# A change to a kernel

A Trainium2 kernel in Tile. Each change is traced through the code before it is run; then its result is given, and at the end why.

## The inputs

From the reference program:

~~~python
D_MODEL = 1024
BATCH = 1
SEQ = 512
DEPTH = 2
N_META = 16
MIX_WIDTH = D_MODEL
ATTN_WIDTH = MIX_WIDTH // 2
CONV_WIDTH = MIX_WIDTH - ATTN_WIDTH
HEAD_DIM = 64
N_Q_HEADS = ATTN_WIDTH // HEAD_DIM
N_KV_HEADS = 2
GROUP = N_Q_HEADS // N_KV_HEADS
KV_WIDTH = N_KV_HEADS * HEAD_DIM
CONV_GROUPS = 8
CONV_K = 3
WINDOW = 128
BLOCK = 128
LEAD_PAD = BLOCK - N_META
ROPE_THETA = 500000.0
ROT_DIM = HEAD_DIM // 4
D_FF = 4 * D_MODEL
IN_WIDTH = ATTN_WIDTH + 2 * KV_WIDTH + 3 * CONV_WIDTH
EPS = 1e-6
kernel_name = 'hymba_swa_sink_shortconv_sandwich'
_drawn_inputs = setup_inputs
def setup_inputs(seed: int = 0) -> dict:
    key = jax.random.key(seed)
    ks = jax.random.split(key, 16)
    f32 = jnp.float32
    def nrm(k, shape, scale):
        return jax.random.normal(k, shape, f32) * scale
    def gain(k, shape):
        return 1.0 + 0.05 * jax.random.normal(k, shape, f32)
    return {
        'x': nrm(ks[0], (BATCH, SEQ, D_MODEL), 1.0),
        'meta_tokens': nrm(ks[1], (N_META, D_MODEL), 1.0),
        'mix_pre_g': gain(ks[2], (DEPTH, D_MODEL)),
        'w_in': nrm(ks[3], (DEPTH, D_MODEL, IN_WIDTH), D_MODEL ** -0.5),
        'conv_w': nrm(ks[4], (DEPTH, CONV_K, CONV_WIDTH), CONV_K ** -0.5),
        'sinks': nrm(ks[5], (DEPTH, N_Q_HEADS), 0.5),
        'attn_out_g': gain(ks[6], (DEPTH, ATTN_WIDTH)),
        'conv_out_g': gain(ks[7], (DEPTH, CONV_WIDTH)),
        'w_out': nrm(ks[8], (DEPTH, MIX_WIDTH, D_MODEL), MIX_WIDTH ** -0.5),
        'mix_post_g': gain(ks[9], (DEPTH, D_MODEL)),
        'mlp_pre_g': gain(ks[10], (DEPTH, D_MODEL)),
        'w_up': nrm(ks[11], (DEPTH, D_MODEL, D_FF), D_MODEL ** -0.5),
        'w_down': nrm(ks[12], (DEPTH, D_FF, D_MODEL), D_FF ** -0.5),
        'mlp_post_g': gain(ks[13], (DEPTH, D_MODEL)),
    }
def setup_inputs(seed=0):
    import zlib
    import numpy as np
    out = dict(_drawn_inputs(seed))
    spreads = {}
    factors = {'sinks': 8.0}
    for name, (base, spread) in spreads.items():
        noise = np.random.default_rng([zlib.crc32(name.encode()), seed]).standard_normal(out[name].shape)
        drawn = base * np.exp(spread * noise) if base else spread * noise
        out[name] = __import__('jax').numpy.asarray(drawn.astype(out[name].dtype))
    for name, factor in factors.items():
        out[name] = (out[name] * factor).astype(out[name].dtype)
    return out
~~~

## The kernel

This version passes the check below.

~~~python
from contextlib import ExitStack
import numpy as np
import concourse.bass as bass
from concourse import mybir
from concourse._compat import with_exitstack
F32 = mybir.dt.float32
F32R = mybir.dt.float32r
AF = mybir.ActivationFunctionType
ALU = mybir.AluOpType
P = 128
D = 1024
KT = D // P
NM = 16
L = 528
LP = 640
PAD = 112
NCH = 4
CAP, PCAP = 7, 5
NA = 5
SCORES_AT = 7
PERIODS = (2, 3, 2, 3, 2, 2, 2, 2)
EPS = 1e-6
NEG = -1.0e30
RA = (0, 272)
RB = (272, 528)
XA = (16, 272)
G_PRE, G_ATT, G_CONV, G_POST, G_MPRE, G_MPOST, G_CW, G_N = 0, 8, 12, 16, 24, 32, 40, 52
@with_exitstack
def trunk_kernel(ctx, tc, xT, gains, sinkb, sinkm, rope, masks, maskm, ident_in, w_in, w_out, w_up, w_down, outT):
    nc = tc.nc
    ACT, DVE, POOL, PE = nc.scalar, nc.vector, nc.gpsimd, nc.tensor
    ACT.preload_act_table_set("natural_log_exp_and_others")
    cp = ctx.enter_context(tc.tile_pool(name="cp", bufs=1))
    wp = ctx.enter_context(tc.tile_pool(name="wp", bufs=1))
    tp = ctx.enter_context(tc.tile_pool(name="tp", bufs=1))
    pp = ctx.enter_context(tc.tile_pool(name="pp", bufs=8, space=bass.MemoryType.PSUM))
    def bank():
        return pp.tile([P, 512], F32, tag="ps", name="ps")
    def tmp(w=272):
        return tp.tile([P, 272], F32, tag="t", name="t", bufs=8)[:, :w]
    h = cp.tile([P, KT, L], F32, name="h")
    z = cp.tile([P, KT, L], F32, name="z")
    a_hi = cp.tile([P, KT, L], F32R, name="a_hi")
    a_lo = cp.tile([P, KT, L], F32R, name="a_lo")
    f_hi = cp.tile([P, KT, L], F32R, name="f_hi")
    f_lo = cp.tile([P, KT, L], F32R, name="f_lo")
    k_hi = cp.tile([P, 2, LP], F32R, name="k_hi")
    k_lo = cp.tile([P, 2, LP], F32R, name="k_lo")
    vv = cp.tile([P, 5, 2, P], F32R, name="vv")
    gt = cp.tile([P, 2, G_N], F32, name="gt")
    sb = cp.tile([P, 2, 8], F32, name="sb")
    sm = cp.tile([64, 2, 2], F32, name="sm")
    rt = cp.tile([P, L], F32, name="rt")
    ct, st, r2, sws = z[:, 4, :], z[:, 5, :], z[:, 7, :], (z[:, 6, :], z[:, 3, :], z[:, 2, :])
    qm = cp.tile([P, 2, 64], F32R, name="qm")
    mk = cp.tile([P, 256], F32, name="mk")
    mkm = cp.tile([64, NM], F32, name="mkm")
    tx = cp.tile([P, 3, 4, L // 2], F32R, name="tx")
    ident = cp.tile([P, P], F32, name="ident")
    ones = cp.tile([P, 2, P], F32, name="ones")
    epst = cp.tile([P, 4], F32, name="epst")
    blocks = []
    for l in range(2):
        blocks += [("in", l, 512), ("in", l, 640)]
        blocks += [("in", l, P * j) for j in range(4)]
        for jp in range(2):
            for base in (1280, 1792, 768):
                blocks += [("in", l, base + 256 * jp + 128 * m) for m in range(2)]
        blocks += [("out", l, m) for m in range(8)]
        for c in range(NCH):
            if c:
                blocks += [("upx", l, (8 * c + 2 * m, n)) for m in range(4) for n in range(7)]
            else:
                blocks += [("up", l, 8 * c + m) for m in range(8)]
            blocks += [("down", l, (c, m)) for m in range(8)]
    size = lambda i: 1 if blocks[i][0] == "upx" else 2
    prepared = []
    last_load = []
    used = [0]
    done = [0]
    taken = [0]
    cap = [CAP]
    def half():
        return wp.tile([P, 4, P], F32, tag="wraw", name="wraw", bufs=5)
    def cast(raw, hi, lo):
        ACT.activation(hi, raw, AF.Copy)
        DVE.tensor_tensor(lo, raw, hi.bitcast(F32), ALU.subtract)
    pair = {}
    def prep_pair(l, m, n):
        if n == 0:
            for name, k, mm in (("A11", 0, m), ("A21", 0, m + 1), ("A22", 4, m + 1), ("A12", 4, m)):
                pair[name] = half()
                nc.sync.dma_start(pair[name], w_up[l].rearrange("(k p) m -> p k m", p=P)[:, k:k + 4, P * mm:P * mm + P])
        flat = lambda t: t.rearrange("p k m -> p (k m)")
        f = wp.tile([P, KT, P], F32R, tag="w", name="wf", bufs=2 * CAP)
        if n == 1:
            pair["S1"], pair["S2"] = (utile()[:, :512].rearrange("p (k m) -> p k m", k=4) for _ in range(2))
            DVE.tensor_tensor(pair["S1"], pair["A21"], pair["A22"], ALU.add)
            DVE.tensor_tensor(pair["S2"], pair["A11"], pair["S1"], ALU.subtract)
        if n == 2:
            pair["S3"] = pair["A21"]
            DVE.tensor_tensor(pair["S3"], pair["A21"], pair["A11"], ALU.subtract)
        if n == 6:
            pair["S4"] = pair["S2"]
            DVE.tensor_tensor(pair["S4"], pair["A12"], pair["S2"], ALU.add)
        cast(pair[("A11", "S2", "S3", "S1", "A12", "A22", "S4")[n]], f[:, 0:4, :], f[:, 4:8, :])
        prepared.append((f[:, 0:4, :], f[:, 4:8, :]))
    def prep(beside=None):
        if len(prepared) == len(blocks):
            return
        taken[0] += size(len(prepared))
        kind, l, sub = blocks[len(prepared)]
        if kind == "upx":
            return prep_pair(l, *sub)
        hi = wp.tile([P, KT, P], F32R, tag="w", name="whi", bufs=2 * CAP)
        lo = wp.tile([P, KT, P], F32R, tag="w", name="wlo", bufs=2 * CAP)
        raws = []
        for i in range(2):
            raw = half()
            raws.append(raw)
            ks = slice(4 * i, 4 * i + 4)
            dma = nc.sync.dma_start
            if kind == "out":
                col = slice(P * sub, P * sub + P)
                if i == 0:
                    for g in range(2):
                        dma(raw[g * 64:(g + 1) * 64], w_out[l, g * 256:(g + 1) * 256, col].rearrange("(j p) m -> p j m", p=64))
                else:
                    dma(raw, w_out[l, 512:1024, col].rearrange("(k p) m -> p k m", p=P))
            elif kind == "down":
                c, m = sub
                dma(raw, w_down[l, c * 1024:(c + 1) * 1024, P * m:P * m + P].rearrange("(k p) m -> p k m", p=P)[:, ks, :])
            else:
                src, off = (w_in, sub) if kind == "in" else (w_up, P * sub)
                last_load[:] = [dma(raw, src[l].rearrange("(k p) m -> p k m", p=P)[:, ks, off:off + P])]
            if beside:
                beside[2 * i]()
                cast(raw, hi[:, ks, :], lo[:, ks, :])
                beside[2 * i + 1]()
        if not beside:
            for i in range(2):
                ks = slice(4 * i, 4 * i + 4)
                cast(raws[i], hi[:, ks, :], lo[:, ks, :])
        prepared.append((hi, lo))
    def wtile():
        used[0] += 1
        return used[0] - 1
    def wtiles(n):
        return [wtile() for _ in range(n)]
    def refill(most=9):
        while len(prepared) < len(blocks) and taken[0] + size(len(prepared)) <= 2 * cap[0] and most:
            prep()
            most -= 1
    def tile_done(most=9):
        taken[0] -= size(done[0])
        done[0] += 1
        refill(most)
    def mm3(ps, whi, wlo, ahi, alo, first, last, onto=False):
        PE.matmul(ps, whi, ahi, start=first, stop=False, skip_group_check=onto)
        PE.matmul(ps, whi, alo, start=False, stop=False, skip_group_check=onto)
        PE.matmul(ps, wlo, ahi, start=False, stop=last, skip_group_check=onto)
    def mm2(ps, a, b, first, last):
        for n in range(2):
            PE.matmul(ps, a[n], b[n], start=first and n == 0, stop=last and n == 1)
    def mms(items, act, hooks={}):
        banks = [bank() for _ in items]
        items = [(prepared[w], r, ev) for w, r, ev in items]
        for k in range(KT):
            ahi, alo = act(k)
            for (w, (t0, t1), _), ps in zip(items, banks):
                mm3(ps[:, :t1 - t0], w[0][:, k, :], w[1][:, k, :], ahi[:, t0:t1], alo[:, t0:t1], k == 0, k == KT - 1)
            if k in hooks:
                hooks[k]()
        return [lambda ev=ev, ps=ps, n=t1 - t0: ev(ps[:, :n]) for (_, (t0, t1), ev), ps in zip(items, banks)]
    def gemm(item, act):
        for ev in mms([item], act):
            ev()
    def act_a(k):
        return a_hi[:, k, :], a_lo[:, k, :]
    def act_f(k):
        return f_hi[:, k, :], f_lo[:, k, :]
    def act_y(k):
        s = k + 4 if k < 4 else k - 4
        return f_hi[:, s, :], f_lo[:, s, :]
    def meansq(acc, which, more=None):
        n = acc.shape[1]
        ps = bank()[:, :n]
        PE.matmul(ps, ones[:, which, :], acc, start=True, stop=more is None)
        if more is not None:
            PE.matmul(ps, ones[:, which, :], more, start=False, stop=True)
        return ps
    def chain(w, out, eps=EPS):
        n = out.shape[1]
        ln, y0, t1 = tmp(n), tmp(n), tmp(n)
        i = 0 if eps else 3
        ACT.activation(ln, w, AF.Ln, scale=-2.0, bias=epst[:, i:i + 1])
        ACT.activation(y0, ln, AF.Exp, scale=-0.5)
        ACT.activation(t1, y0, AF.Square)
        DVE.scalar_tensor_tensor(t1, w, -0.5 * eps, t1, ALU.add, ALU.mult)
        DVE.scalar_tensor_tensor(out, t1, 1.5, y0, ALU.add, ALU.mult)
    def utile():
        return tp.tile([P, L + 2], F32, tag="u", name="u", bufs=2)
    def stile(n):
        return tp.tile([P, 272], F32, tag="s", name="s", bufs=2)[:, :n]
    pend = []
    def flush():
        while pend:
            pend.pop(0)()
    accs = {}
    held = set()
    last_sq = []
    def new_acc(name):
        accs[name] = tp.tile([P, L], F32, tag="acc", name="acc", bufs=2)
        held.discard(name)
    def add_sq(name, first, src, r, eng=None):
        t0, t1 = r
        acc = accs[name][:, t0:t1]
        if first and name not in held:
            ACT.activation(acc, src, AF.Square)
        else:
            sq = tmp(t1 - t0) if t1 - t0 <= 272 else utile()[:, :t1 - t0]
            ACT.activation(sq, src, AF.Square)
            return (eng or DVE).tensor_tensor(acc, acc, sq, ALU.add)
    def split(hi, lo, src):
        ACT.activation(hi, src, AF.Copy)
        DVE.tensor_tensor(lo, src, hi.bitcast(F32), ALU.subtract)
    def hold(name):
        new_acc(name)
        held.add(name)
    def pre_rstd(r, name):
        t0, t1 = r
        w = meansq(accs["h"][:, t0:t1], 0)
        if name not in held:
            hold(name)
        acc = accs[name][:, t0:t1]
        if name == "c":
            chain(w, rt[:, t0:t1])
            ACT.activation(acc, w, AF.Identity, scale=-8 * EPS, bias=epst[:, 2:3])
        else:
            ACT.activation(acc, w, AF.Square, scale=-2 * (8 * EPS) ** 0.5, bias=epst[:, 1:2])
    class Post:
        def __init__(self, l, col, r, nxt):
            self.l, self.col, self.r, self.nxt = l, col, r, nxt
            self.late = None
        def start(self):
            t0, t1 = self.r
            self.s = stile(t1 - t0)
            chain(meansq(accs["z"][:, t0:t1], 0, last_sq.pop() if last_sq else None), self.s, EPS if self.col == G_POST else 0.0)
            held.discard("z")
        def step(self, k):
            t0, t1 = self.r
            hk = h[:, k, t0:t1]
            t = tmp(t1 - t0)
            c = self.col + k
            if self.col == G_POST or self.nxt is None:
                self.dve = DVE.tensor_tensor(t, z[:, k, t0:t1], self.s, ALU.mult)
            else:
                self.dve = DVE.scalar_tensor_tensor(t, z[:, k, t0:t1], gt[:, self.l, c:c + 1], self.s, ALU.mult, ALU.mult)
            DVE.tensor_tensor(hk, hk, t, ALU.add)
            if self.nxt is None:
                self.store(nc.sync, k)
                return
            l2, c2 = self.nxt
            g = gt[:, l2, c2 + k:c2 + k + 1]
            self.act = ACT.activation(a_hi[:, k, t0:t1], hk, AF.Copy, scale=g)
            add_sq("h", k == 0, hk, self.r)
            self.flush()
            def late():
                DVE.scalar_tensor_tensor(a_lo[:, k, t0:t1], hk, g, a_hi[:, k, t0:t1].bitcast(F32), ALU.mult, ALU.subtract)
            self.late = late
        def store(self, queue, k):
            t0, t1 = self.r
            queue.dma_start(outT.rearrange("(k p) t -> p k t", p=P)[:, k, t0 - NM:t1 - NM], h[:, k, t0:t1])
        def finish(self):
            t0, t1 = self.r
            n = t1 - t0
            self.start()
            both = self.s.unsqueeze(1).to_broadcast([P, 2, n])
            for k in range(0, KT, 2):
                t = utile()[:, :2 * n].rearrange("p (k t) -> p k t", k=2)
                hk = h[:, k:k + 2, t0:t1]
                DVE.tensor_tensor(t, z[:, k:k + 2, t0:t1], both, ALU.mult)
                DVE.tensor_tensor(hk, hk, t, ALU.add)
                (nc.sync, nc.scalar)[k // 2 % 2].dma_start(
                    outT.rearrange("(k p) t -> p k t", p=P)[:, k:k + 2, t0 - NM:t1 - NM], hk)
        def flush(self):
            if self.late:
                self.late()
            self.late = None
        def steps(self, i):
            self.step(2 * i)
            self.step(2 * i + 1)
            if i == 3:
                self.flush()
    class Start(Post):
        def start(self):
            pass
        def step(self, k):
            t0, t1 = self.r
            hk = h[:, k, t0:t1]
            g = gt[:, 0, G_PRE + k:G_PRE + k + 1]
            self.act = ACT.activation(a_hi[:, k, t0:t1], hk, AF.Copy, scale=g)
            self.flush()
            def late():
                DVE.scalar_tensor_tensor(a_lo[:, k, t0:t1], hk, g, a_hi[:, k, t0:t1].bitcast(F32), ALU.mult, ALU.subtract)
            self.late = late
        pool = None
        def load(self, i):
            t0, t1 = self.r
            nc.sync.dma_start(h[:, 2 * i:2 * i + 2, t0:t1], xT.rearrange("(k p) t -> p k t", p=P)[:, 2 * i:2 * i + 2, t0:t1])
        def sums(self, i):
            for k in (2 * i, 2 * i + 1):
                s = add_sq("h", k == 0, h[:, k, self.r[0]:self.r[1]], self.r)
                self.pool = s if k == 3 else self.pool
        def steps(self, i):
            super().steps(i)
            if self.r == RB:
                self.sums(i)
    ACT.dma_start(gt, gains)
    POOL.memset(ones[:, 0, :], -0.5 / 1024)
    warm = bank()
    for n in range(10):
        PE.matmul(warm[:, :P], ones[:, 0, :], ones[:, 0, :], start=True, stop=True)
    POOL.memset(ones[:, 1, :], -0.5 / 512)
    for i, c in enumerate((EPS, EPS * (8 * EPS) ** 0.5, 4 * EPS * EPS, 0.0)):
        POOL.memset(epst[:, i:i + 1], c)
    new_acc("h")
    def first_tiles(act, pB, rA, rB, nxt):
        items, tables, after, pcap, norm = nxt
        w = wtiles(NA)
        iA, iB = items(w, 0), items(w, 1)
        evs = []
        def rstd_a():
            pre_rstd(rA, norm)
            tables(0)
        initial = isinstance(pB, Start)
        at = (2, 4) if initial else (3, 5)
        groups = [(i,) for i in range(NA)] if initial else [(0, 1, 2), (3,), (4,)]
        steps = iter(range(4))
        for group in groups:
            i = group[0]
            hooks = {}
            if i == 0:
                hooks = {1 if initial else 4: pB.start}
            if i == at[0]:
                hooks = {at[1]: rstd_a}
            if not initial:
                evs += mms([iA[j] for j in group], act, hooks)
            elif i == 0:
                evs += mms(iA[:2], act)
            elif i >= 2:
                evs += mms([iA[i]], act, hooks)
            ready = [evs] if initial else [evs[:3]] if i == at[0] else [[ev] for ev in evs]
            if i >= at[0]:
                for run in ready:
                    waiting = pend[:]
                    pend.clear()
                    for ev in run:
                        ev()
                    for f in waiting:
                        f()
                evs = [] if initial else evs[3:] if i == at[0] else []
            for n in (0, 1)[:1 if len(group) == 1 else 2]:
                m = next(steps, None)
                if m is not None:
                    pB.steps(m)
            after(group[-1])
        cap[0] = pcap
        evs = mms(iB[:3], act)
        pre_rstd(rB, norm)
        tables(1)
        flush()
        for ev in evs:
            ev()
            tile_done()
        for i in range(3, NA):
            waiting = pend[:]
            pend.clear()
            gemm(iB[i], act)
            for f in waiting:
                f()
            tile_done()
    def boundary(l, w, act, col, post, nxt):
        rA, rB = xrange(l)
        pA, pB = post(rA), post(rB)
        add = col == G_MPOST
        col = (l, col)
        n = len(w)
        for i in range(n):
            ev, = mms([(w[i], rB, z_evac(8 - n + i, rB, add, True, col))], act, {7: pA.start} if i == 0 else {})
            ev()
            if 0 < i < 5:
                pA.steps(i - 1)
            if 0 < i < 5 and nxt:
                with tc.issue_after(pA.dve.ins), tc.issue_after(pA.act.ins):
                    tile_done(1)
            else:
                tile_done(1)
        if nxt is None:
            pB.finish()
            return
        first_tiles(act_a, pB, rA if post(rA).nxt[0] == l else RA, rB, nxt)
    def xrange(l):
        return (RA if l == 0 else XA, RB)
    def z_evac(m, r, add, final, col):
        t0, t1 = r
        l, c = col
        g = gt[:, l, c + m:c + m + 1]
        def ev(ps):
            zz = z[:, m, t0:t1]
            if add:
                DVE.tensor_tensor(zz, zz, ps, ALU.add)
                if final and l == 1 and m == 7 and r == RB:
                    sq = tmp(t1 - t0)
                    ACT.activation(sq, zz, AF.Square)
                    last_sq.append(sq)
                elif final:
                    add_sq("z", m == 0, zz, r)
                if final:
                    if l == 1:
                        ACT.activation(zz, zz, AF.Copy, scale=g)
            elif final:
                ACT.activation(zz, ps, AF.Copy, scale=g)
                add_sq("z", m == 0, ps, r)
            else:
                ACT.activation(zz, ps, AF.Copy)
        return ev
    class Mixer:
        def __init__(self, l):
            self.l = l
            self.xr = xrange(l)
            self.v_later = []
            self.nsw = {}
        def tables(self, n):
            t0, t1 = (RA, RB)[n]
            nc.sync.dma_start(ct[:, t0:t1], rope[0][:, t0:t1])
            nc.sync.dma_start(st[:, t0:t1], rope[1][:, t0:t1])
            ACT.activation(r2[:, t0:t1], rt[:, t0:t1], AF.Square)
            DVE.tensor_tensor(ct[:, t0:t1], ct[:, t0:t1], rt[:, t0:t1], ALU.mult)
            DVE.tensor_tensor(st[:, t0:t1], st[:, t0:t1], rt[:, t0:t1], ALU.mult)
            for sw in sws:
                POOL.memset(sw[:, t0:t1], 0.0)
        def rope_evac(self, parts, r, meta=None):
            t0, t1 = r
            def ev(ps):
                n = t1 - t0
                raw = tmp(n)
                ACT.activation(raw, ps, AF.Copy)
                n2 = self.nsw.setdefault(t1, 0)
                sw = sws[n2 % 3][:, t0:t1]
                self.nsw[t1] += 1
                for b in (0, 64):
                    nc.sync.dma_start(sw[b:b + 8, :], raw[b + 8:b + 16, :])
                    nc.sync.dma_start(sw[b + 8:b + 16, :], raw[b:b + 8, :])
                def rest():
                    u = tmp(n)
                    DVE.tensor_tensor(u, sw, st[:, t0:t1], ALU.mult)
                    DVE.tensor_tensor(raw, raw, ct[:, t0:t1], ALU.mult)
                    DVE.tensor_tensor(raw, raw, u, ALU.add)
                    parts(raw)
                    if meta is not None:
                        c = 2 * (meta % 2) * NM
                        self.q_parts([qm[:, meta // 2, c + n * NM:c + n * NM + NM] for n in range(2)], raw[:, 0:NM])
                pend.append(rest)
            return ev
        def v_evac(self, n):
            t0, t1 = (RA, RB)[n]
            def ev(ps):
                vT = utile()
                pad = PAD if n == 0 else 0
                if pad:
                    POOL.memset(vT[:, :pad], 0.0)
                DVE.tensor_tensor(vT[:, pad:pad + t1 - t0], ps, rt[:, t0:t1], ALU.mult)
                b0, nb = (0, 3) if n == 0 else (3, 2)
                def later():
                    bk = bank()
                    for b in range(nb):
                        PE.transpose(bk[:, b * P:(b + 1) * P], vT[:, b * P:(b + 1) * P], ident)
                    split(vv[:, b0:b0 + nb, :, 0:64], vv[:, b0:b0 + nb, :, 64:P],
                          bk[:, :nb * P].rearrange("p (b g c) -> p b g c", b=nb, g=2))
                self.v_later.append(later)
            return ev
        def k_evac(self, n):
            t0, t1 = (RA, RB)[n]
            cols = slice(PAD + t0, PAD + t1)
            def parts(raw):
                for half in (0, 1):
                    for g in range(2):
                        src = slice(64 * g, 64 * g + 64)
                        dst = src if half == 0 else slice(64 - 64 * g, P - 64 * g)
                        ACT.activation(k_hi[dst, g, cols], raw[src], AF.Copy)
                for half in (0, 1):
                    for g in range(2):
                        src = slice(64 * g, 64 * g + 64)
                        dst = src if half == 0 else slice(64 - 64 * g, P - 64 * g)
                        DVE.tensor_tensor(k_lo[dst, g, cols], raw[src], k_hi[src, g, cols].bitcast(F32), ALU.subtract)
            return self.rope_evac(parts, (t0, t1))
        def q_parts(self, q, raw):
            for g in range(2):
                src = slice(64 * g, 64 * g + 64)
                ACT.activation(q[g][src], raw[src], AF.Copy)
            for g in range(2):
                src, dst = slice(64 * g, 64 * g + 64), slice(64 - 64 * g, P - 64 * g)
                DVE.tensor_tensor(q[g][dst], raw[src], q[g][src].bitcast(F32), ALU.subtract)
        def q_evac(self, j, n):
            t0, t1 = self.xr[n]
            q = [f[:, j, t0:t1] for f in (f_hi, f_lo)]
            return self.rope_evac(lambda raw: self.q_parts(q, raw), (t0, t1), j if t0 == 0 else None)
        def items(self, w, n):
            r = (RA, RB)[n]
            return [(w[0], r, self.k_evac(n)), (w[1], r, self.v_evac(n)),
                    ] + [(w[2 + j], self.xr[n], self.q_evac(j, n)) for j in range(NA - 2)]
        def after(self, i):
            if i == NA - 1:
                self.v_later[0]()
    def mixer(l, mx, mlp_first):
        xr = xrange(l)
        cr = (RA if l == 0 else (NM - 2, RA[1]), RB)
        new_acc("a")
        yat = z
        def softmax(S, nh, sink, rows, keys, mxt):
            ng = tp.tile([P, 4], F32, tag="ng", name="ng", bufs=3)[:rows, :nh]
            dn = tp.tile([P, 4], F32, tag="dn", name="dn", bufs=3)[:rows, :nh]
            se = tp.tile([P, 4], F32, tag="se", name="se", bufs=3)[:rows, :nh]
            DVE.tensor_tensor(mxt, mxt, sink, ALU.max)
            DVE.tensor_scalar(ng, mxt, -1.0, None, ALU.mult)
            DVE.tensor_tensor(se, sink, mxt, ALU.subtract)
            ACT.activation(se, se, AF.Exp)
            for i in range(nh):
                ACT.activation(S[:, i, keys], S[:, i, keys], AF.Exp, bias=ng[:, i:i + 1], accum_out=dn[:, i:i + 1])
            def rest():
                DVE.tensor_tensor(dn, dn, se, ALU.add)
                DVE.reciprocal(dn, dn)
                for i in range(nh):
                    DVE.tensor_scalar(S[:, i, keys], S[:, i, keys], dn[:, i:i + 1], None, ALU.mult)
            pend.append(rest)
        def masked(out, ps, mask, mxt):
            DVE.tensor_tensor_reduce(out=out, in0=ps, in1=mask, scale=0.125, scalar=NEG, op0=ALU.add, op1=ALU.max,
                                     accum_out=mxt)
        sbufs, pbufs = {}, {}
        def scores(i, g):
            S = wp.tile([P, 4, 256], F32, tag="w", name="S", bufs=2 * CAP)
            mxt = tp.tile([P, 4], F32, tag="mx", name="mx", bufs=3)
            q0 = NM + 128 * i
            ks = slice(128 * i, 128 * i + 256)
            keys = slice(PAD if i == 0 else 0, 256)
            if i == 0:
                POOL.memset(S[:, :, :PAD], 0.0)
            for jp in range(2):
                bk = bank()
                for jj in range(2):
                    j = 2 * jp + jj
                    sc = bk[:, jj * 256:(jj + 1) * 256]
                    q = (f_hi, f_lo)[j % 2][:, 2 * g + j // 2, q0:q0 + 128]
                    mm2(sc, (q, q), (k_hi[:, g, ks], k_lo[:, g, ks]), True, True)
                for jj in range(2):
                    j = 2 * jp + jj
                    masked(S[:, j, keys], bk[:, jj * 256:(jj + 1) * 256][:, keys], mk[:, keys], mxt[:, j:j + 1])
            softmax(S, 4, sb[:, l, 4 * g:4 * g + 4], P, keys, mxt)
            sbufs[(i, g)] = S
        def pT():
            return wp.tile([P, 2, 512], F32R, tag="w", name="p", bufs=2 * CAP)
        def transp(i, g):
            S = sbufs.pop((i, g))
            pbufs[(i, g)] = []
            for kb in range(2):
                bk = bank()
                for j in range(4):
                    PE.transpose(bk[:, j * P:(j + 1) * P], S[:, j, kb * P:(kb + 1) * P], ident)
                p = pT()
                split(p[:, 0, :], p[:, 1, :], bk)
                pbufs[(i, g)].append((p[:, 0, :], p[:, 1, :]))
        def attend(i, g):
            ybk = bank()
            for kb, (phi, plo) in enumerate(pbufs.pop((i, g))):
                mm2(ybk, (vv[:, i + kb, g, :],) * 2, (phi, plo), kb == 0, kb == 1)
            q0 = NM + 128 * i
            rows = slice(g * 64, (g + 1) * 64)
            y = pT()[:64, 0].bitcast(F32)
            ACT.activation(y, ybk[64:P], AF.Copy)
            DVE.tensor_tensor(yat[rows, 0:4, q0:q0 + 128], ybk[:64].rearrange("p (j q) -> p j q", j=4),
                              y.rearrange("p (j q) -> p j q", j=4), ALU.add)
        def meta_scores():
            S = stile(256)[:64].rearrange("p (a b) -> p a b", a=2)
            mxt = tp.tile([P, 4], F32, tag="mx", name="mx", bufs=3)[:64, :2]
            keys = slice(PAD, P)
            POOL.memset(S[:, :, :PAD], 0.0)
            for g in range(2):
                bk = bank()
                mm2(bk[:64, 0:P], (qm[:, g, :],) * 2, (k_hi[:, g, 0:P], k_lo[:, g, 0:P]), True, True)
                masked(S[:, g, keys], bk[:64, keys], mkm, mxt[:, g:g + 1])
            softmax(S, 2, sm[:, l, :], 64, keys, mxt)
            sbufs["m"] = S
        def meta_transp():
            S = sbufs.pop("m")
            bk = bank()
            for g in range(2):
                PE.transpose(bk[:, g * 64:(g + 1) * 64], S[:, g, :], ident[:64, :64])
            p = pT()
            split(p[:, 0, :P], p[:, 1, :P], bk[:, :P])
            pbufs["m"] = (p[:, 0, :P], p[:, 1, :P])
        def meta_attend():
            ps = pbufs.pop("m")
            ybk = bank()
            y = pT()[:64, 0, :P].bitcast(F32)
            for g in range(2):
                mm2(ybk[:, g * 64:(g + 1) * 64], (vv[:, 0, g, :],) * 2, [p[:, g * 64:(g + 1) * 64] for p in ps], True, True)
            ACT.activation(y, ybk[64:P, :P], AF.Copy)
            for g in range(2):
                cols = slice(g * 64, (g + 1) * 64)
                DVE.tensor_tensor(yat[cols, 0:4, 0:NM], ybk[:64, cols].rearrange("p (j q) -> p j q", j=4),
                                  y[:, cols].rearrange("p (j q) -> p j q", j=4), ALU.add)
        us = {}
        def c_evac(j, r):
            t0, t1 = r
            def ev(ps):
                if j not in us:
                    us[j] = utile()
                    POOL.memset(us[j][:, 0:2], 0.0)
                DVE.tensor_tensor(us[j][:, 2 + t0:2 + t1], ps, r2[:, t0:t1], ALU.mult)
            return ev
        def h_evac(j, r):
            t0, t1 = r
            def ev(ps):
                u = us[j][:, 2 + t0:2 + t1]
                DVE.tensor_tensor(u, u, ps, ALU.mult)
            return ev
        def b_evac(j, r):
            t0, t1 = r
            def ev(ps):
                n = t1 - t0
                w = [gt[:, l, G_CW + 4 * x + j:G_CW + 4 * x + j + 1] for x in range(3)]
                u = us[j]
                t = tmp(n)
                ACT.activation(t, u[:, 2 + t0:2 + t1], AF.Copy, scale=w[2])
                for x in (1, 0):
                    t2 = tmp(n)
                    ACT.activation(t2, u[:, x + t0:x + t1], AF.Copy, scale=w[x])
                    DVE.tensor_tensor(t, t, t2, ALU.add)
                y = z[:, 4 + j, t0:t1]
                DVE.tensor_tensor(y, t, ps, ALU.mult)
                add_sq("c", j == 0, y, r)
            return ev
        def group_norm(src, dst, name, col, r):
            t0, t1 = r
            box = []
            def factor():
                box.append(stile(t1 - t0))
                chain(meansq(accs[name][:, t0:t1], 1), box[0], 0.0 if name == "c" else EPS)
            def out(j):
                y = tmp(t1 - t0)
                DVE.scalar_tensor_tensor(y, z[:, src + j, t0:t1], gt[:, l, col + j:col + j + 1], box[0], ALU.mult, ALU.mult)
                hi, lo = f_hi[:, dst + j, t0:t1], f_lo[:, dst + j, t0:t1]
                ACT.activation(hi, y, AF.Copy)
                box[1:] = [lambda: DVE.tensor_tensor(lo, y, hi.bitcast(F32), ALU.subtract)]
            def step(j):
                late = box[1:]
                if j < 4:
                    out(j)
                for f in late:
                    f()
            return [factor] + [lambda j=j: step(j) for j in range(5)]
        def attn_sums(r):
            t0, t1 = r
            for j in range(4):
                add_sq("a", j == 0, yat[:, j, t0:t1], r)
        def attn_norm(n):
            return group_norm(0, 4, "a", G_ATT, xr[n])
        def conv_norm(n):
            return group_norm(4, 0, "c", G_CONV, xr[n])
        def at_once(steps):
            return lambda: [f() for f in steps]
        plan = [("q", j, n) for j in range(NA - 2, 4) for n in range(2)]
        for jp in range(2):
            for kind in "chb":
                t = [(kind, 2 * jp + m, n) for m in range(2) for n in range(2)]
                if kind == "b" and jp == 1:
                    t = [t[0], t[2], t[1], t[3]]
                plan += t
        between = {}
        def put(i, *fs):
            between.setdefault(i, []).extend(fs)
        order = [(i, g) for i in range(4) for g in range(2)]
        S = [lambda i=i, g=g: scores(i, g) for i, g in order]
        T = [lambda i=i, g=g: transp(i, g) for i, g in order]
        A = [lambda i=i, g=g: attend(i, g) for i, g in order]
        put(1, mx.v_later[1])
        at = SCORES_AT
        put(at, S[0])
        put(at + 1, S[1])
        if l == 0:
            put(at + 2, meta_scores)
            put(at + 5, meta_transp)
            put(at + 6, meta_attend)
        pos = at + 3
        for n in range(8):
            put(pos, T[n])
            put(pos + 1, A[n])
            if n == 3:
                put(pos + 1, lambda: attn_sums(xr[0]))
                put(pos + 3, *attn_norm(0))
            if n == 7:
                put(pos + 1, lambda: attn_sums(RB))
            if n + 2 < 8:
                put(pos + 1, S[n + 2])
            pos += PERIODS[n]
        put(len(plan) - 2, *conv_norm(0))
        tiles = {}
        for i, (kind, j, n) in enumerate(plan):
            if (kind, j) not in tiles:
                tiles[(kind, j)] = wtile()
            r = (xr if kind in "qb" else cr)[n]
            ev = {"q": lambda: mx.q_evac(j, n), "c": lambda: c_evac(j, r), "h": lambda: h_evac(j, r),
                  "b": lambda: b_evac(j, r)}[kind]()
            waiting = pend[:]
            pend.clear()
            gemm((tiles[(kind, j)], r, ev), act_a)
            for f in waiting:
                f()
            if n == 1:
                tile_done()
            for f in between.pop(i, []):
                f()
        for i in sorted(between):
            for f in between[i]:
                f()
        flush()
        held.discard("c")
        new_acc("z")
        new_acc("h")
        cap[0] = CAP
        refill()
        w = wtiles(6)
        evs = mms([(w[m], xr[0], z_evac(m, xr[0], False, True, (l, G_POST))) for m in range(4)], act_y,
                  {1: at_once(attn_norm(1)), 3: at_once(conv_norm(1))})
        for ev in evs:
            ev()
        for m in range(4, 6):
            gemm((w[m], xr[0], z_evac(m, xr[0], False, True, (l, G_POST))), act_y)
        for m in range(2):
            gemm((w[m], xr[1], z_evac(m, xr[1], False, True, (l, G_POST))), act_y)
            tile_done()
        for m in range(6, 8):
            w.append(wtile())
            gemm((w[m], xr[0], z_evac(m, xr[0], False, True, (l, G_POST))), act_y)
        boundary(l, w[2:], act_y, G_POST, lambda r: Post(l, G_POST, r, (l, G_MPRE)), mlp_first)
    def f_evac(m, r):
        t0, t1 = r
        def ev(ps):
            f = tmp(t1 - t0) if t1 - t0 <= 272 else utile()[:, :t1 - t0]
            DVE.tensor_scalar(f, ps, 0.0, None, ALU.max)
            ACT.activation(f, f, AF.Square)
            split(f_hi[:, m, t0:t1], f_lo[:, m, t0:t1], f)
        return ev
    def fast(l):
        n = L // 2 if l == 0 else 256
        c0 = xrange(l)[0][0]
        N0, N1 = slice(c0, c0 + n), slice(c0 + n, c0 + 2 * n)
        view = lambda t: t.rearrange("p a b -> p (a b)")[:, :4 * n].rearrange("p (k t) -> p k t", k=4)
        tv = [view(k_hi), view(k_lo), view(vv.rearrange("p a b c -> p a (b c)"))] + [tx[:, i, :, :n] for i in range(3)]
        T = {"T1": (a_hi[:, 0:4, N1], a_lo[:, 0:4, N1]), "T2": tv[0:2], "T3": tv[2:4], "T4": tv[4:6]}
        for name, ks, N in (("B11", slice(0, 4), N0), ("B21", slice(4, 8), N0), ("B22", slice(4, 8), N1)):
            T[name] = (a_hi[:, ks, N], a_lo[:, ks, N])
        return N0, N1, T
    def fast_sums(l, k):
        N0, N1, T = fast(l)
        n = N0.stop - N0.start
        g1, g2 = (gt[:, l, G_MPRE + i:G_MPRE + i + 1] for i in (k, k + 4))
        d, x, t2, t3, t4 = (tmp(n) for _ in range(5))
        parts = lambda name: [t[:, k, :] for t in T[name]]
        DVE.tensor_tensor(d, h[:, k, N1], h[:, k, N0], ALU.subtract)
        ACT.activation(x, h[:, k + 4, N1], AF.Copy, scale=g2)
        hi, lo = parts("T1")
        ACT.activation(hi, d, AF.Copy, scale=g1)
        DVE.scalar_tensor_tensor(t2, d, g1, x, ALU.mult, ALU.subtract)
        DVE.scalar_tensor_tensor(lo, d, g1, hi.bitcast(F32), ALU.mult, ALU.subtract)
        DVE.scalar_tensor_tensor(t3, h[:, k, N1], g1, x, ALU.mult, ALU.subtract)
        split(*parts("T2"), t2)
        DVE.scalar_tensor_tensor(t4, h[:, k + 4, N0], g2, t2, ALU.mult, ALU.add)
        split(*parts("T3"), t3)
        split(*parts("T4"), t4)
    def fast_pair(l, m):
        N0, N1, T = fast(l)
        n = N0.stop - N0.start
        b1, b6, b7, b5 = (bank()[:, :n] for _ in range(4))
        def product(ps, name, onto=False):
            whi, wlo = prepared[wtile()]
            hi, lo = T[name]
            for k in range(4):
                mm3(ps, whi[:, k, :], wlo[:, k, :], hi[:, k, :], lo[:, k, :], not onto and k == 0, k == 3, onto)
            tile_done()
        def plus(a, ps):
            t = tmp(n)
            DVE.tensor_tensor(t, a, ps, ALU.add)
            return t
        def out(x, m, N):
            ACT.activation(x, x, AF.Relu)
            ACT.activation(x, x, AF.Square)
            split(f_hi[:, m, N], f_lo[:, m, N], x)
        product(b1, "B11")
        p1 = tmp(n)
        ACT.activation(p1, b1, AF.Copy)
        product(b6, "T2")
        u2 = plus(p1, b6)
        product(b7, "T3")
        u3 = plus(u2, b7)
        product(b5, "T1")
        out(plus(u3, b5), m + 1, N1)
        product(b1, "B21", True)
        x = tmp(n)
        DVE.tensor_scalar(x, b1, 0.0, None, ALU.max)
        ACT.activation(x, x, AF.Square)
        split(f_hi[:, m, N0], f_lo[:, m, N0], x)
        product(b7, "T4", True)
        out(plus(u2, b7), m + 1, N0)
        product(b5, "B22", True)
        out(plus(u2, b5), m, N1)
    def mlp_items(l):
        xr = xrange(l)
        return (lambda w, n: [(w[m], xr[n], f_evac(m, xr[n])) for m in range(NA)]), (lambda n: None), (lambda i: None), CAP, "z"
    def mlp(l, nxt, first):
        xr = xrange(l)
        full = xr if l == 0 else [(xr[0][0], xr[1][1])]
        def one(evac, act):
            w = wtile()
            for r in full:
                gemm((w, r, evac(r)), act)
            tile_done()
        for c in range(NCH):
            if c == 0:
                for m in range(NA, 8):
                    one(lambda r: f_evac(m, r), act_a)
            else:
                for m in range(0, 8, 2):
                    fast_pair(l, m)
            last = c == NCH - 1
            if last:
                new_acc("h")
            for m in range(2 if last else 8):
                one(lambda r: z_evac(m, r, c > 0, last, (l, G_MPOST)), act_f)
                if c == 0 and m < 4:
                    fast_sums(l, m)
        if nxt is not None:
            clear_pad()
        w = wtiles(6)
        for m in range(6):
            gemm((w[m], xr[0], z_evac(2 + m, xr[0], True, True, (l, G_MPOST))), act_f)
        boundary(l, w, act_f, G_MPOST, lambda r: Post(l, G_MPOST, r, nxt), first)
    def clear_pad():
        for t in (k_hi, k_lo):
            POOL.memset(t[:, :, :PAD].bitcast(F32), 0.0)
    m0, m1 = Mixer(0), Mixer(1)
    first = [(m.items, m.tables, m.after, PCAP, "c") for m in (m0, m1)]
    sA, sB = Start(0, 0, RA, (0, 0)), Start(0, 0, RB, (0, 0))
    prep((lambda: sA.load(0), lambda: sA.steps(0), lambda: sA.load(1), lambda: sA.steps(1)))
    prep((lambda: sA.load(2), lambda: sA.steps(2), lambda: sA.load(3), lambda: sA.steps(3)))
    for i in range(4):
        prep()
        with tc.issue_after(last_load[0].ins):
            sB.load(i)
        sA.sums(i)
    refill()
    with tc.issue_after(sA.pool.ins):
        POOL.dma_start(ident, ident_in)
        POOL.dma_start(sb, sinkb)
        POOL.dma_start(sm, sinkm)
        POOL.dma_start(mk, masks)
        POOL.dma_start(mkm, maskm)
    clear_pad()
    first_tiles(act_a, sB, RA, RB, first[0])
    mixer(0, m0, mlp_items(0))
    mlp(0, (1, G_PRE), first[1])
    mixer(1, m1, mlp_items(1))
    mlp(1, None, None)
def _rope_tables():
    pos = np.arange(L, dtype=np.float32)
    inv = np.power(np.float32(500000.0), -np.arange(0, 16, 2, dtype=np.float32) / np.float32(16))
    ang = (pos[None, :] * inv[:, None]).astype(np.float32)
    c, s = np.cos(ang).astype(np.float32), np.sin(ang).astype(np.float32)
    t = np.zeros((2, P, L), np.float32)
    t[0] = 1.0
    for b in (0, 64):
        t[0, b:b + 8], t[0, b + 8:b + 16] = c, c
        t[1, b:b + 8], t[1, b + 8:b + 16] = -s, s
    return t
def _masks():
    i = np.arange(P)[:, None]
    j = np.arange(256)[None, :]
    m = np.where((j <= i + P) & (j > i), 0.0, NEG).astype(np.float32)
    t = (np.arange(64) % NM)[:, None]
    mm = np.where(np.arange(NM)[None, :] <= t, 0.0, NEG).astype(np.float32)
    return m, mm
def _columns(v):
    return v.reshape(v.shape[0], -1, P).transpose(2, 0, 1)
def kernel(**inputs):
    import concourse.bacc as _bacc
    import concourse.tile as _tile
    from concourse.bass_utils import run_bass_kernel_spmd as _run
    a = {k: np.asarray(v) for k, v in inputs.items()}
    xT = np.ascontiguousarray(np.concatenate([a["meta_tokens"], a["x"][0]], axis=0).T)
    att = a["attn_out_g"].reshape(2, 2, 4, 64).transpose(1, 3, 0, 2).reshape(P, 2, 4)
    cw = a["conv_w"].reshape(2, 3, 4, P).transpose(3, 0, 1, 2).reshape(P, 2, 12)
    gains = np.ascontiguousarray(np.concatenate(
        [_columns(a["mix_pre_g"]), att, _columns(a["conv_out_g"]), _columns(a["mix_post_g"]),
         _columns(a["mlp_pre_g"]), _columns(a["mlp_post_g"]), cw], axis=2))
    sinkb = np.ascontiguousarray(np.broadcast_to(a["sinks"][None], (P, 2, 8)))
    sinkm = np.ascontiguousarray(np.repeat(a["sinks"].reshape(2, 2, 4).transpose(2, 0, 1), NM, axis=0))
    masks, maskm = _masks()
    arrays = {
        "xT": xT, "gains": gains, "sinkb": sinkb, "sinkm": sinkm, "rope": _rope_tables(), "masks": masks,
        "maskm": maskm, "ident": np.eye(P, dtype=np.float32),
        "w_in": np.ascontiguousarray(a["w_in"]), "w_out": np.ascontiguousarray(a["w_out"]),
        "w_up": np.ascontiguousarray(a["w_up"]), "w_down": np.ascontiguousarray(a["w_down"]),
    }
    nc = _bacc.Bacc("TRN2", target_bir_lowering=False, num_devices=1, dynamic_dma_scratch_size=1024)
    args = [nc.dram_tensor(f"in_{n}", v.shape, mybir.dt.from_np(v.dtype), kind="ExternalInput").ap()
            for n, v in arrays.items()]
    args.append(nc.dram_tensor("outT", (D, 512), F32, kind="ExternalOutput").ap())
    with _tile.TileContext(nc, schedule_with_timeline_sim=True) as tc:
        trunk_kernel(tc, *args)
    r = _run(nc, [{f"in_{n}": v for n, v in arrays.items()}], core_ids=[0])
    return np.ascontiguousarray(r.results[0]["outT"].T)[None]
~~~

## The check

Each version is built for the chip and then run in the instruction-level simulator with its race detector on. The run must end, and the outputs must be finite and agree with the reference within bounds. A version can fail by a data race, a semaphore race, a deadlock, NaN or inf, wrong values, a read of memory that it has not written, or a refusal by the build. The simulator fills memory that was never written with NaN and refuses most reads of bytes that still belong to an earlier tile. Tile gives a tile its slot at its first write; tiles of one tag take their slots in the order in which the code first writes them, while other ready work may be reordered; a deadlock over slots is found when the kernel is built. The race detector takes semaphore waits and drains, with what follows from them, as order. Queue order serves between TensorE's matmuls and transposes, except in the row-tile case below; on another engine it does not order a compute instruction's write after an earlier compute instruction's read, whatever the distance. It also counts as data races, when nothing orders them, two engines on one PSUM bank and 32-partition quadrant, reads included; two matmuls from different row tiles of one tiling mode into one bank and quadrant; and two Pool instructions in which different Q7 cores both read or both write the same 16 partitions, the cores being counted from each operand's start partition. A wait on an engine's compute instruction covers its earlier compute instructions. Most reads of SBUF or PSUM bytes last written under another tensor's name are refused, padding included.

## Change 1, to the kernel above

~~~diff
--- before.py
+++ after.py
@@ -17,8 +17,8 @@
 NCH = 4
 CAP, PCAP = 7, 5
 NA = 5
-SCORES_AT = 7
-PERIODS = (2, 3, 2, 3, 2, 2, 2, 2)
+SCORES_AT = 4
+PERIODS = (2, 2, 3, 2, 2, 3, 2, 2)
 EPS = 1e-6
 NEG = -1.0e30
 RA = (0, 272)
@@ -326,7 +326,7 @@
         POOL.memset(epst[:, i:i + 1], c)
     new_acc("h")
     def first_tiles(act, pB, rA, rB, nxt):
-        items, tables, after, pcap, norm = nxt
+        items, tables, pcap, norm = nxt
         w = wtiles(NA)
         iA, iB = items(w, 0), items(w, 1)
         evs = []
@@ -364,7 +364,6 @@
                 m = next(steps, None)
                 if m is not None:
                     pB.steps(m)
-            after(group[-1])
         cap[0] = pcap
         evs = mms(iB[:3], act)
         pre_rstd(rB, norm)
@@ -510,9 +509,6 @@
             r = (RA, RB)[n]
             return [(w[0], r, self.k_evac(n)), (w[1], r, self.v_evac(n)),
                     ] + [(w[2 + j], self.xr[n], self.q_evac(j, n)) for j in range(NA - 2)]
-        def after(self, i):
-            if i == NA - 1:
-                self.v_later[0]()
     def mixer(l, mx, mlp_first):
         xr = xrange(l)
         cr = (RA if l == 0 else (NM - 2, RA[1]), RB)
@@ -622,23 +618,22 @@
         def h_evac(j, r):
             t0, t1 = r
             def ev(ps):
-                u = us[j][:, 2 + t0:2 + t1]
-                DVE.tensor_tensor(u, u, ps, ALU.mult)
+                u = us[j]
+                DVE.tensor_tensor(u[:, 2 + t0:2 + t1], u[:, 2 + t0:2 + t1], ps, ALU.mult)
+                def taps():
+                    w = [gt[:, l, G_CW + 4 * x + j:G_CW + 4 * x + j + 1] for x in range(3)]
+                    first = max(t0, xr[0][0])
+                    y = z[:, 4 + j, first:t1]
+                    ACT.activation(y, u[:, 2 + first:2 + t1], AF.Copy, scale=w[2])
+                    for x in (1, 0):
+                        DVE.scalar_tensor_tensor(y, u[:, x + first:x + t1], w[x], y, ALU.mult, ALU.add)
+                pend.append(taps)
             return ev
         def b_evac(j, r):
             t0, t1 = r
             def ev(ps):
-                n = t1 - t0
-                w = [gt[:, l, G_CW + 4 * x + j:G_CW + 4 * x + j + 1] for x in range(3)]
-                u = us[j]
-                t = tmp(n)
-                ACT.activation(t, u[:, 2 + t0:2 + t1], AF.Copy, scale=w[2])
-                for x in (1, 0):
-                    t2 = tmp(n)
-                    ACT.activation(t2, u[:, x + t0:x + t1], AF.Copy, scale=w[x])
-                    DVE.tensor_tensor(t, t, t2, ALU.add)
                 y = z[:, 4 + j, t0:t1]
-                DVE.tensor_tensor(y, t, ps, ALU.mult)
+                DVE.tensor_tensor(y, y, ps, ALU.mult)
                 add_sq("c", j == 0, y, r)
             return ev
         def group_norm(src, dst, name, col, r):
@@ -684,7 +679,8 @@
         S = [lambda i=i, g=g: scores(i, g) for i, g in order]
         T = [lambda i=i, g=g: transp(i, g) for i, g in order]
         A = [lambda i=i, g=g: attend(i, g) for i, g in order]
-        put(1, mx.v_later[1])
+        put(0, mx.v_later[0])
+        put(2, mx.v_later[1])
         at = SCORES_AT
         put(at, S[0])
         put(at + 1, S[1])
@@ -698,13 +694,12 @@
             put(pos + 1, A[n])
             if n == 3:
                 put(pos + 1, lambda: attn_sums(xr[0]))
-                put(pos + 3, *attn_norm(0))
+                put(pos + 4, *attn_norm(0))
             if n == 7:
                 put(pos + 1, lambda: attn_sums(RB))
             if n + 2 < 8:
                 put(pos + 1, S[n + 2])
             pos += PERIODS[n]
-        put(len(plan) - 2, *conv_norm(0))
         tiles = {}
         for i, (kind, j, n) in enumerate(plan):
             if (kind, j) not in tiles:
@@ -732,7 +727,7 @@
         refill()
         w = wtiles(6)
         evs = mms([(w[m], xr[0], z_evac(m, xr[0], False, True, (l, G_POST))) for m in range(4)], act_y,
-                  {1: at_once(attn_norm(1)), 3: at_once(conv_norm(1))})
+                  {0: at_once(conv_norm(0)), 4: at_once(attn_norm(1)), 6: at_once(conv_norm(1))})
         for ev in evs:
             ev()
         for m in range(4, 6):
@@ -817,7 +812,7 @@
         out(plus(u2, b5), m, N1)
     def mlp_items(l):
         xr = xrange(l)
-        return (lambda w, n: [(w[m], xr[n], f_evac(m, xr[n])) for m in range(NA)]), (lambda n: None), (lambda i: None), CAP, "z"
+        return (lambda w, n: [(w[m], xr[n], f_evac(m, xr[n])) for m in range(NA)]), (lambda n: None), CAP, "z"
     def mlp(l, nxt, first):
         xr = xrange(l)
         full = xr if l == 0 else [(xr[0][0], xr[1][1])]
@@ -850,7 +845,7 @@
         for t in (k_hi, k_lo):
             POOL.memset(t[:, :, :PAD].bitcast(F32), 0.0)
     m0, m1 = Mixer(0), Mixer(1)
-    first = [(m.items, m.tables, m.after, PCAP, "c") for m in (m0, m1)]
+    first = [(m.items, m.tables, PCAP, "c") for m in (m0, m1)]
     sA, sB = Start(0, 0, RA, (0, 0)), Start(0, 0, RB, (0, 0))
     prep((lambda: sA.load(0), lambda: sA.steps(0), lambda: sA.load(1), lambda: sA.steps(1)))
     prep((lambda: sA.load(2), lambda: sA.steps(2), lambda: sA.load(3), lambda: sA.steps(3)))
~~~

### Trace

1. The diff, hunk by hunk.
- `SCORES_AT` 7 to 4, new `PERIODS`: moves S, T, A and the meta steps in `between`; touches tags "w", "ps", "s", "mx", f_hi/f_lo, z[:, 0:4].
- `after` leaves `first_tiles`, `Mixer`, `mlp_items` and `first`: tuples go from 5 to 4 entries; the call of `v_later[0]` leaves `first_tiles`.
- `h_evac` queues `taps`, which writes `z[:, 4 + j, first:t1]` from `us[j]`.
- `b_evac` becomes `y = y * ps` in place on z.
- `put(0, v_later[0])`, `put(2, v_later[1])`: tag "u" (2 slots), `vv`, one bank each.
- `attn_norm(0)` goes to `pos + 4`; `conv_norm(0)` leaves the plan.
- The hooks of the first out-projection `mms` become {0, 4, 6}.

2. Tuples. `items, tables, pcap, norm = nxt` meets 4 entries from both producers. Closed.

3. Plan indices (26 entries): 0-1 q3; 2-5 c0,c0,c1,c1; 6-9 h0,h0,h1,h1; 10-13 b0,b0,b1,b1; 14-17 c2,c2,c3,c3; 18-21 h2,h2,h3,h3; 22-25 b(2,0),b(3,0),b(2,1),b(3,1). With at = 4, pos runs 7, 9, 11, 14, 16, 18, 21, 23. S0 at 4, S1 at 5, meta at 6, 9, 10; T0 7, A0/S2 8; T1 9, A1/S3 10; T2 11, A2/S4 12; T3 14, A3/sums/S5 15; T4 16, A4/S6 17; `attn_norm(0)` 18, then T5 18; A5/S7 19; T6 21, A6 22; T7 23, A7 24. Each T comes at least one index after its S, so the softmax `rest` in `pend` has run.

4. Are q and the rope tables finished in time? The `rest` of q(3,0) runs at index 1, that of q(3,1) at index 2 after the c0 gemm. S0 at 4 and S1 at 5 read complete f_hi/f_lo[:, 0:4]. `taps` overwrites z[:,4] (ct) from index 7 and z[:,5] (st) from index 9, after the last rope read at index 2; z[:,6] (a `sws` buffer) from 19. z[:,7] is `r2`, last read by c3 at index 17; taps for j = 3 write it at 21 and 22. A0 at 8 overwrites z[:,2], z[:,3], also after index 2. All are views of the one tile z, whose access history orders the writes.

5. Tag "u". vT0 and vT1 hold both slots from `first_tiles`. vT0 is last read by the transposes at index 0, vT1 at index 2. `us[0]` is first written at index 2 (POOL memset) and takes vT0's slot; `us[1]` at index 4 takes vT1's. The DVE split at index 2 stands behind the c0 evacuation, which needs only vT0's slot. `us[0]` is released after index 8, `us[1]` after index 10; `us[2]`, `us[3]` come at 14 and 16. The `prep_pair` use of `utile` lies many blocks further on. No cycle. `ident` is loaded before either use.

6. `taps` values. Layer 0: first = t0, ranges (0,272) and (272,528). taps for h(j,0) read u columns 0..273, all written by then and, the two memset columns apart, multiplied; taps for h(j,1) read 272..529. The h(j,1) gemm's evacuation writes columns 274.. only, so it does not disturb them. Layer 1: t0 = 14, first = 16, reads u from column 16, which c wrote as `2 + 14`. `b_evac` covers `xr`, (16,272), the same columns. Taps of h(1,1) run at index 10, before b(1,1) at 13; taps of h(3,1) run at 22, b(3,1) is 25; taps of h(3,0) at 21, b(3,0) at 23. ACT writes y, then DVE reads it: SBUF operands, all from partition 0, legal. The sum w2·u[t] + w1·u[t-1] + w0·u[t-2] is as before.

7. `attn_norm(0)` at 18 writes f[:, 4:8, xr[0]], where no q lives; it follows `attn_sums` at 15, which follows A0..A3 covering tokens 16..272 and `meta_attend` at 10. Tag "s": the meta S lives from 6 to 9, the factor from 18. No clash.

8. The hooks. In `mms`:
`ahi, alo = act(k)`, then `mm3(...)`, then `if k in hooks: hooks[k]()`. The hook runs after the matmuls of its own k. `act_y` maps `s = k + 4 if k < 4 else k - 4`: k = 0..3 read slots 4..7 (attention, written at 18), k = 4..7 read slots 0..3 (conv). `conv_norm(0)` is `group_norm(4, 0, "c", ...)` and writes slots 0..3 on xr[0] after k = 0, before k = 4 reads slot 0. Is q still needed there? S7 at 19 was the last reader; earlier this write stood at index 24. Its input accs["c"] on xr[0] is complete at 23. The read at k = 4 finds conv data.

9. Does `conv_norm(0)` survive `new_acc("z")` and `new_acc("h")` standing before it? Tag "acc" has 2 slots, held by "c" and "a". `accs["c"]` still names its tile, and "z" is first written in `z_evac` after `mms` returns, after the hooks at 4 and 6 have read "a" and "c" for the last time. `conv_norm(1)` already read "c" at this place. The slot is free when "z" asks.

10. z during the hooks: `group_norm` reads z[:, 4+j] and z[:, j]; the evacuations that overwrite z[:, 0:4, xr[0]] come after all hooks. Hooks 4 and 6 write only RB columns of f, which this `mms` does not read; the first RB gemm comes later.

11. PSUM in that `mms`: 4 banks held, plus one `meansq` bank per hook, three in all, 7 of 8 even without reuse. Tag "s": three factors in turn on 2 slots; the third waits for the conv(0) factor, whose readers precede it on DVE. Tag "t" (8 slots): the tmps in `chain` and `out` are each released within a step.

12. Tag "w", 14 slots, PCAP gives weights 10, leaving 4. `cap[0] = pcap` is set in `first_tiles`, and the three `tile_done` calls and two more bring `taken` down to 10 before index 4. Layer 0 by index: 4-5 S0, S1 (2). 7: T0 takes p (3); S0 frees after the transposes, and the second p takes a slot (3). 8: y takes the fourth; A0 frees p, p, y; S2 joins S1 (2). 9: `meta_transp` p_m (3), T1 first p (4). The second p needs S1's slot: S1 is released by the kb = 1 PE transposes, which depend on a bank and not on that p, so it frees. Held: S2, p_m, p, p (4).

13. Index 10: `meta_attend` comes first. Its y, first written by `ACT.activation(y, ybk[64:P, :P], AF.Copy)`, needs a fifth slot. p_m is last read by the `mm2` calls before that copy, so its slot frees with no ACT or DVE work behind y. y takes it. `attend(1)`: its `mm2` frees both p, y takes one, S3 another. Are the weights at 10 here? A prep follows only a `tile_done`, at odd indices, whose tile's matmuls are already issued on PE; the count stays 10. Later periods hold at most S, S, p, then S, p, p, y: the same pattern as index 9 without p_m. Closed.

14. Weighing. No unwritten read, wrong column or slot cycle was found. The tightest points are the four spare "w" slots at indices 9-10, closed by PE readers releasing S1 and p_m, and the k = 4 read of slot 0, closed by the hook at k = 0. The forecast is a pass, with a slot deadlock as the remaining risk.

Verdict before the run: it passes the check (chance of passing: 80 in 100).

### Result

The version passed the check. It also gave the right result on a Trainium2 chip.

## Why change 1 passed

A near version read memory that it had not written, or went out of bounds:

~~~text
RuntimeError: Attempt to read data for sbuf tensor u_8169 (id: 915) accessed memory that's potentially conflicting with
  - u_7706 (line 202, id: 867)
~~~

From that version to this one:

~~~diff
--- before.py
+++ after.py
@@ -623,8 +623,9 @@
                 def taps():
                     w = [gt[:, l, G_CW + 4 * x + j:G_CW + 4 * x + j + 1] for x in range(3)]
-                    y = z[:, 4 + j, t0:t1]
-                    ACT.activation(y, u[:, 2 + t0:2 + t1], AF.Copy, scale=w[2])
+                    first = max(t0, xr[0][0])
+                    y = z[:, 4 + j, first:t1]
+                    ACT.activation(y, u[:, 2 + first:2 + t1], AF.Copy, scale=w[2])
                     for x in (1, 0):
-                        DVE.scalar_tensor_tensor(y, u[:, x + t0:x + t1], w[x], y, ALU.mult, ALU.add)
+                        DVE.scalar_tensor_tensor(y, u[:, x + first:x + t1], w[x], y, ALU.mult, ALU.add)
                 pend.append(taps)
             return ev
~~~

The tightest place is the read of `u` in `taps` in layer 1. There `cr[0]` is `(NM - 2, RA[1])` = (14, 272). `c_evac` writes `us[j][:, 2 + t0:2 + t1]`, columns 16..273, and the memset covers only `0:2`, so columns 2..15 are never written under that tile.

The line `first = max(t0, xr[0][0])` gives first = 16, so `u[:, x + first:x + t1]` starts at column 17 for x = 1 and 16 for x = 0. Both are written. In layer 0, first = t0 = 0 and the memset covers columns 0 and 1.

The near version read `u[:, x + t0:x + t1]`, starting at columns 15 and 14. The rule comes from the check and the message: most reads of bytes still belonging to an earlier tile are refused. `u_8169` and `u_7706` share tag "u" with its 2 slots. They are likely layer 1's `us[0]` and the `vT` that held the slot before it.

In the kernel before the change, the same reads stood in `b_evac`, whose range is `xr`, starting at 16. Moving them to `h_evac` brought in `cr`.

The stale values would reach only z columns 14 and 15, which the layer 1 `xr` ranges skip, so harm on a chip is unlikely (not run).

The trace in hindsight. Step 6 decided it: "first = 16, reads u from column 16, which c wrote as `2 + 14`". Step 14 did not rank this read among the tightest points, though the near version failed on it.

In step 11, the `y` of `out` is not released within its own step: the subtract kept in `box` reads it in the next step, for which the 8 slots leave room. Step 13 holds one false statement, the first below. None of these changes the outcome.
- Step 13, `tile_done` "at odd indices": the reordered last group has n = 0, 0, 1, 1 at 22..25, so it is called at 24 and 25, not at 23.
- Step 13, "at most S, S, p": a later T takes its second p only after its transposes have released an S.

The pass settles the remaining doubt of a deadlock over "w" slots.

To carry over. When a shifted read such as a convolution tap moves into a function called with another column range, recompute its lowest column for each layer and compare it with the columns written under that tile's own name.
